# A change to a kernel

A Trainium2 kernel in Tile. Each change is traced through the code before it is run; then its result is given, and at the end why.

## The inputs

From the reference program:

~~~python
D_MODEL = 2048
BATCH = 1
SEQ = 256
DEPTH = 2
N_MIXERS = 4
HEAD_DIM = 128
N_HEADS = D_MODEL // HEAD_DIM
N_KV_HEADS = 4
GROUP = N_HEADS // N_KV_HEADS
INNER = N_HEADS * HEAD_DIM
KV_WIDTH = N_KV_HEADS * HEAD_DIM
IDX_HEADS = 16
IDX_DIM = 64
DSA_TOPK = 256
MOBA_BLOCK = 256
MOBA_TOPK = 3
RET_HEADS = 8
RET_QK_DIM = D_MODEL // RET_HEADS
RET_V_DIM = 2 * RET_QK_DIM
RET_INNER = RET_HEADS * RET_V_DIM
RET_CHUNK = 128
Q_BLOCK = 128
ROPE_THETA = 10000.0
EPS = 1e-6
NEG = -1e30
A_WIDTHS = (INNER, KV_WIDTH, KV_WIDTH, INNER, IDX_HEADS * IDX_DIM, IDX_DIM, IDX_HEADS)
B_WIDTHS = (INNER, KV_WIDTH, KV_WIDTH, INNER)
C_WIDTHS = (RET_HEADS * RET_QK_DIM, RET_HEADS * RET_QK_DIM, RET_INNER, RET_INNER)
D_WIDTHS = (INNER, INNER, INNER, INNER, N_HEADS)
DEPTH_2 = 1
N_MEM = 256
MIX_W = D_MODEL // 2
GLA_HEADS = 4
GLA_DV = MIX_W // GLA_HEADS
GLA_DK = GLA_DV // 2
GLA_RANK = 16
GLA_TAU = 16.0
GLA_CHUNK = 64
SB_HEADS = 8
SB_DH = MIX_W // SB_HEADS
SB_BLOCK = 128
def setup_inputs(seed=0):
    out = dict(first_inputs(seed))
    for name, value in second_inputs(seed + 1).items():
        if name != "x":
            out[name + "_2"] = value
    return out
def setup_inputs(seed=0):
    import zlib
    import numpy as np
    out = dict(_drawn_inputs(seed))
    spreads = {}
    factors = {'a_q_norm': 8.0,
     'a_k_norm': 8.0,
     'b_norm': 8.0,
     'b_q_norm': 8.0,
     'b_k_norm': 8.0,
     'attn_norm_2': 9.866,
     'gla_b_a_2': 4.2,
     'gla_out_norm_2': 64.0,
     'sb_q_norm_2': 200.0,
     'sb_k_norm_2': 200.0,
     'mem_norm_2': 108.352,
     'mem_q_norm_2': 26.526,
     'mem_k_norm_2': 94.482,
     'ffn_norm_2': 32.421}
    for name, (base, spread) in spreads.items():
        noise = np.random.default_rng([zlib.crc32(name.encode()), seed]).standard_normal(out[name].shape)
        drawn = base * np.exp(spread * noise) if base else spread * noise
        out[name] = __import__('jax').numpy.asarray(drawn.astype(out[name].dtype))
    for name, factor in factors.items():
        out[name] = (out[name] * factor).astype(out[name].dtype)
    return out
~~~

## The kernel

This version passes the check below. Parts that the changes do not touch are left out, as marked.

~~~python
from contextlib import ExitStack
import numpy as np
import concourse.bass as bass
import concourse.tile as tile
from concourse import mybir
from concourse._compat import with_exitstack
F32 = mybir.dt.float32
F32R = mybir.dt.float32r
I32 = mybir.dt.int32
AF = mybir.ActivationFunctionType
OP = mybir.AluOpType
AX = mybir.AxisListType
P = 128
T = 256
NT = 2
D = 2048
KG = 2
EPS = 1e-6
NEG = -1e30
C_ID, C_COS, C_SIN, C_COS6, C_SIN6, C_CB = 0, 128, 384, 640, 768, 896
C_A = 1152
C_STRICT, C_NLATER, C_NONES, C_CUM, C_SFX, C_GM, C_IND = 0, 128, 256, 384, 512, 640, 768
C_B = 770
@with_exitstack
def two_blocks_kernel(ctx: ExitStack, tc: tile.TileContext, x_t, x_n, mem_t, mem_n, wa_in, wa_out,
                      wb_in, wb_out, w2_in, w_kv, w_br_gla, w_br_sb, w_br_mem, w_o, w_gu, w_down,
                      gcol, grow, w2b, const_a, const_b, out):
    nc = tc.nc
    cp = ctx.enter_context(tc.tile_pool(name="cp", bufs=1))
    wp = ctx.enter_context(tc.tile_pool(name="wp", bufs=1))
    up = ctx.enter_context(tc.tile_pool(name="up", bufs=1))
    pl = ctx.enter_context(tc.tile_pool(name="pl", bufs=4, space=bass.MemoryType.PSUM))
    pt = ctx.enter_context(tc.tile_pool(name="pt", bufs=2, space=bass.MemoryType.PSUM))
    pa = ctx.enter_context(tc.tile_pool(name="pa", bufs=2, space=bass.MemoryType.PSUM))
    def lin_ps():
        return pl.tile([P, 512], F32, name="lin")
    def tp_ps():
        return pt.tile([P, 512], F32, name="tp")
    def at_ps():
        return pa.tile([P, 512], F32, name="at")
    X = cp.tile([P, NT, D], F32, name="X")
    gc = cp.tile([P, 80], F32, name="gc")
    cid = cp.tile([P, P], F32, name="cid")
    neghalf = cp.tile([P, 16], F32, name="neghalf")
    nc.gpsimd.dma_start(gc, gcol)
    nc.gpsimd.dma_start(cid, const_a[:, C_ID:C_ID + P])
    nc.vector.memset(neghalf, -0.5)
    def unit(i):
        return up.tile([P, 2, 8, T], F32R, name=f"u{i}")
    def sl(t, n=P):
        return slice(t * n, t * n + n)
    def piece(w, k0, c0, n):
        raw = wp.tile([P, KG, 512], F32, name="raw", bufs=5)
        hi = wp.tile([P, KG, 512], F32R, name="hi", bufs=3)
        lo = wp.tile([P, KG, 512], F32R, name="lo", bufs=3)
        nc.sync.dma_start(raw[:, :, :n],
                          w[k0 * P:(k0 + KG) * P, c0:c0 + n].rearrange("(k p) n -> p k n", p=P))
        nc.scalar.copy(hi[:, :, :n], raw[:, :, :n])
        nc.vector.tensor_sub(lo[:, :, :n], raw[:, :, :n], hi[:, :, :n].bitcast(F32))
        return hi, lo
    def linear(units, w, c0, n, k0=0, nk=16, hook=None):
        ps = [lin_ps() for _ in range(NT)]
        for g in range(nk // KG):
            if hook is not None:
                hook(g * KG)
            hi, lo = piece(w, k0 + g * KG, c0, n)
            for j in range(KG):
                kt = g * KG + j
                u, s = units[kt // 8], kt % 8
                for t in range(NT):
                    xh, xl = u[:, 0, s, sl(t)], u[:, 1, s, sl(t)]
                    nc.tensor.matmul(ps[t][:, :n], xh, hi[:, j, :n], start=(kt == 0), stop=False)
                    nc.tensor.matmul(ps[t][:, :n], xh, lo[:, j, :n], start=False, stop=False)
                    nc.tensor.matmul(ps[t][:, :n], xl, hi[:, j, :n], start=False, stop=(kt == nk - 1))
        return ps
    def split(u, s0, n, cols, src):
        hi = u[:, 0, s0:s0 + n, cols]
        nc.scalar.copy(hi, src)
        nc.vector.tensor_sub(u[:, 1, s0:s0 + n, cols], src, hi.bitcast(F32))
    def split_gain(u, s, cols, src, g):
        hi = u[:, 0, s, cols]
        nc.scalar.activation(hi, src, AF.Copy, scale=g)
        nc.vector.scalar_tensor_tensor(u[:, 1, s, cols], src, g, hi.bitcast(F32),
                                       op0=OP.mult, op1=OP.subtract)
    def transposes(src, n=4):
        ps = tp_ps()
        for i in range(n):
            nc.tensor.transpose(ps[:, sl(i)], src[:, sl(i)], cid)
        return ps
    def split_t(units, kt0, t, src):
        ps = transposes(src)
        split(units[kt0 // 8], kt0 % 8, 4, sl(t), ps.rearrange("p (k q) -> p k q", k=4))
    def split_t_gain(units, kt0, t, src, gi):
        ps = transposes(src)
        for i in range(4):
            kt = kt0 + i
            split_gain(units[kt // 8], kt % 8, sl(t), ps[:, sl(i)], gc[:, gi * 16 + kt:gi * 16 + kt + 1])
    def power(pool, dst, src, scale, n, tag):
        v = pool.tile([P, 16], F32, name=f"v_{tag}", tag="pv", bufs=4)
        nc.vector.tensor_scalar(v[:, :n], src, scale, EPS, op0=OP.mult, op1=OP.add)
        nc.gpsimd.tensor_tensor(dst, v[:, :n], neghalf[:, :n], op=OP.pow)
    def square_sum(pool, src, w, dst):
        scr = pool.tile([P, 512], F32, name="scr")
        nc.scalar.activation(scr[:, :w], src, AF.Square, accum_out=dst)
    def layer_rstd(pool, ss, name):
        r = cp.tile([P, NT], F32, name=name)
        m = pool.tile([P, NT], F32, name="m_" + name)
        nc.vector.reduce_sum(out=m, in_=ss, axis=AX.X)
        power(pool, r, m, 1.0 / D, NT, name)
        return r
    def out_proj(pool, units, w, gi, next_units, name, k0=0, nk=16):
        ss = cp.tile([P, NT, 4], F32, name="ss_" + name)
        for c in range(4):
            cs = sl(c, 512)
            ps = linear(units, w, c * 512, 512, nk=nk)
            for t in range(NT):
                nc.vector.tensor_add(X[:, t, cs], ps[t], X[:, t, cs])
                split_t_gain(next_units, 4 * c, t, X[:, t, cs], gi)
                square_sum(pool, X[:, t, cs], 512, ss[:, t, c:c + 1])
        return layer_rstd(pool, ss, "r_" + name)
    def hv(ap, h):
        return ap.rearrange("p (h d) -> p h d", h=h)
    with tc.tile_pool(name="ab", bufs=1) as ab:
        ca = ab.tile([P, C_A - P], F32, name="ca")
        nc.gpsimd.dma_start(ca, const_a[:, P:])
        gr = ab.tile([P, 4, P], F32, name="gr")
        nc.gpsimd.dma_start(gr, grow[:, :512].rearrange("p (g d) -> p g d", g=4))
        def cc(off, n):
            return ca[:, off - P:off - P + n]
# ... lines 130 to 134 left out
        def rope_tables(gi):
            ct = ab.tile([P, NT, P], F32, name=f"ct{gi % 2}", tag=f"ct{gi % 2}")
            st = ab.tile([P, NT, P], F32, name=f"st{gi % 2}", tag=f"st{gi % 2}")
            g = gr[:, gi]
            nc.gpsimd.tensor_tensor(ct, cos, g[:, None, :].to_broadcast([P, NT, P]), op=OP.mult)
            for lo, hi in ((0, 64), (64, 0)):
                nc.gpsimd.tensor_tensor(st[:, :, lo:lo + 64], sin[:, :, lo:lo + 64],
                                        g[:, None, hi:hi + 64].to_broadcast([P, NT, 64]), op=OP.mult)
            return ct, st
        def rope_heads(ps, t, tabs):
            ct, st = tabs
            v = hv(ps, 4)
            ta = ab.tile([P, 4, P], F32, name="ta", bufs=2)
            tb = ab.tile([P, 4, P], F32, name="tb", bufs=2)
            nc.vector.tensor_mul(ta, v, ct[:, t][:, None, :].to_broadcast([P, 4, P]))
            for lo, hi in ((0, 64), (64, 0)):
                nc.vector.tensor_mul(tb[:, :, lo:lo + 64], v[:, :, hi:hi + 64],
                                     st[:, t, lo:lo + 64][:, None, :].to_broadcast([P, 4, 64]))
            nc.vector.tensor_tensor(ta, ta, tb, op=OP.add)
            return ta
        def head_scales(ps, rs, t, mul):
            ss = ab.tile([P, 4], F32, name="hss", bufs=4)
            for h in range(4):
                square_sum(ab, ps[:, sl(h)], P, ss[:, h:h + 1])
            v = ab.tile([P, 4], F32, name="hsv", bufs=4)
            s = ab.tile([P, 4], F32, name="hs", bufs=4)
            nc.vector.tensor_scalar(v, ss, rs[:, t:t + 1], rs[:, t:t + 1], op0=OP.mult, op1=OP.mult)
            power(ab, v, v, 1.0 / P, 4, "hs")
            nc.vector.tensor_scalar(s, v, rs[:, t:t + 1], mul, op0=OP.mult, op1=OP.mult)
            return s
        def k_consume(ps, rs, tabs, kT):
            for t in range(NT):
                s = head_scales(ps[t], rs, t, 1.0)
                rot = rope_heads(ps[t], t, tabs)
                kn = ab.tile([P, 512], F32, name="kn", tag="sg", bufs=2)
                nc.vector.tensor_tensor(hv(kn, 4), rot, s[:, :, None].to_broadcast([P, 4, P]), op=OP.mult)
                tp = transposes(kn)
                nc.scalar.copy(kT[:, :, sl(t)], hv(tp, 4))
        def attention(g, ps, rs, tabs, kT, vS, bias):
            qT = ab.tile([P, 4, T], F32, name="qT", bufs=2)
            og = ab.tile([P, NT, 512], F32, name="og", bufs=2)
            sq = []
            for t in range(NT):
                sq.append(head_scales(ps[t], rs, t, P ** -0.5))
                rot = rope_heads(ps[t], t, tabs)
                tp = transposes(rot.rearrange("p h d -> p (h d)"))
                nc.scalar.copy(qT[:, :, sl(t)], hv(tp, 4))
            for t in range(NT):
                w = P * (t + 1)
                sp = ab.tile([P, 4, T], F32, name="sp", bufs=2)
                mx = ab.tile([P, 4], F32, name="mx", bufs=2)
                nb = ab.tile([P, 4], F32, name="nb", bufs=2)
                sm = ab.tile([P, 4], F32, name="sm", bufs=2)
                ri = ab.tile([P, 4], F32, name="ri", bufs=2)
                per = 512 // w
                for h0 in range(0, 4, per):
                    s_ps = at_ps()
                    for j in range(per):
                        h = h0 + j
                        nc.tensor.matmul(s_ps[:, sl(j, w)], qT[:, h, sl(t)], kT[:, g, :w],
                                         start=True, stop=True)
                    for j in range(per):
                        h = h0 + j
                        nc.vector.tensor_tensor_reduce(sp[:, h, :w], s_ps[:, sl(j, w)], bias[t], 1.0, -3e38,
                                                       OP.add, OP.max, mx[:, h:h + 1])
                nc.vector.scalar_tensor_tensor(nb, mx, -1.0, sq[t], op0=OP.mult, op1=OP.mult)
                for h in range(4):
                    nc.scalar.activation(sp[:, h, :w], sp[:, h, :w], AF.Exp, bias=nb[:, h:h + 1],
                                         scale=sq[t][:, h:h + 1], accum_out=sm[:, h:h + 1])
                nc.vector.reciprocal(ri, sm)
                pT = []
                for b in range(t + 1):
                    tp = tp_ps()
                    for h in range(4):
                        nc.tensor.transpose(tp[:, sl(h)], sp[:, h, sl(b)], cid)
                    pb = ab.tile([P, 4, P], F32, name="pT", bufs=3)
                    nc.scalar.copy(pb, hv(tp, 4))
                    pT.append(pb)
                o_ps = at_ps()
                for h in range(4):
                    for b in range(t + 1):
                        nc.tensor.matmul(o_ps[:, sl(h)], pT[b][:, h], vS[:, b, sl(g)],
                                         start=(b == 0), stop=(b == t))
                nc.vector.tensor_mul(hv(og[:, t], 4), hv(o_ps, 4), ri[:, :, None].to_broadcast([P, 4, P]))
            return og
        def gated(ps, rs, og, units, g):
            for t in range(NT):
                sg = ab.tile([P, 512], F32, name="sg", bufs=2)
                nc.scalar.activation(sg, ps[t], AF.Silu, scale=rs[:, t:t + 1])
                nc.vector.tensor_tensor(sg, sg, og[:, t], op=OP.mult)
                split_t(units, 4 * g, t, sg)
        def k_part(h_units, w_in, rs, tk, hook=None, after=None):
            kT = ab.tile([P, 4, T], F32, name="kT")
            ps = linear(h_units, w_in, 2048, 512, hook=hook)
            if after is not None:
                after()
            k_consume(ps, rs(), tk(), kT)
            return kT
        def v_part(h_units, w_in, rs):
            vS = ab.tile([P, NT, 512], F32, name="vS")
            ps = linear(h_units, w_in, 2560, 512)
            for t in range(NT):
                nc.scalar.activation(vS[:, t], ps[t], AF.Copy, scale=rs[:, t:t + 1])
            return vS
        def groups(h_units, o_units, w_in, rs, tq, kT, vS, bias):
            for g in range(4):
                ps = linear(h_units, w_in, g * 512, 512)
                og = attention(g, ps, rs, tq, kT, vS, bias)
                ps = linear(h_units, w_in, 3072 + g * 512, 512)
                gated(ps, rs, og, o_units, g)
        hA = [unit(0), unit(1)]
        oA = [unit(2), unit(3)]
        def load_x(kt):
            if kt % 4:
                return
            raw = wp.tile([P, 4, T], F32, name="xraw", tag="raw", bufs=5)
            nc.sync.dma_start(raw, x_t[kt * P:(kt + 4) * P, :].rearrange("(k p) t -> p k t", p=P))
            for j in range(4):
                k = kt + j
                split_gain(hA[k // 8], k % 8, slice(0, T), raw[:, j], gc[:, k:k + 1])
        state = {}
        def load_x_rows():
            ssx = ab.tile([P, NT, 4], F32, name="ssx")
            for t in range(NT):
                nc.sync.dma_start(X[:, t], x_n[sl(t)])
                for j in range(4):
                    square_sum(ab, X[:, t, sl(j, 512)], 512, ssx[:, t, j:j + 1])
            state["rA"] = layer_rstd(ab, ssx, "rA")
        kT = k_part(hA, wa_in, lambda: state["rA"], lambda: rope_tables(1), hook=load_x, after=load_x_rows)
        rA = state["rA"]
        with tc.tile_pool(name="ix", bufs=1) as ix:
            kiT = ix.tile([P, T], F32, name="kiT")
            wi = ix.tile([P, NT, 16], F32, name="wi")
            acc = ix.tile([P, NT, T], F32, name="acc")
            def rope_idx(ps, n, t):
                v = hv(ps[:, :n * 64], n)
                ta = ab.tile([P, 6, 64], F32, name="ita", tag="ta", bufs=2)
                tb = ab.tile([P, 6, 64], F32, name="itb", tag="tb", bufs=2)
                r = rA[:, t:t + 1]
                nc.vector.scalar_tensor_tensor(ta[:, :n], v, r, cos6[:, t][:, None, :].to_broadcast([P, n, 64]),
                                               op0=OP.mult, op1=OP.mult)
                for lo, hi in ((0, 32), (32, 0)):
                    nc.vector.scalar_tensor_tensor(
                        tb[:, :n, lo:lo + 32], v[:, :, hi:hi + 32], r,
                        sin6[:, t, lo:lo + 32][:, None, :].to_broadcast([P, n, 32]), op0=OP.mult, op1=OP.mult)
                return ta, tb
            def scores(ps_pair, heads):
                n = len(heads)
                qiT = ix.tile([P, 3, T], F32, name="qiT", bufs=2)
                for t in range(NT):
                    ta, tb = rope_idx(ps_pair[t], n, t)
                    nc.vector.tensor_tensor(ta[:, :n], ta[:, :n], tb[:, :n], op=OP.add)
                    tp = transposes(ta.rearrange("p h d -> p (h d)"), n // 2)
                    nc.scalar.copy(qiT[:, :n // 2, sl(t)], hv(tp[:, :n * 64], n // 2))
                for p in range(n // 2):
                    banks = [at_ps() for _ in range(2)]
                    for t in range(NT):
                        for j in range(2):
                            nc.tensor.matmul(banks[j][:, t * P:t * P + P * (t + 1)], qiT[sl(j, 64), p, sl(t)],
                                             kiT[sl(j, 64), :P * (t + 1)], start=True, stop=True)
                    for j in range(2):
                        h = heads[2 * p + j]
                        rel = ix.tile([P, 384], F32, name="rel", bufs=2)
                        nc.scalar.activation(rel, banks[j][:, :384], AF.Relu)
                        for t in range(NT):
                            w = P * (t + 1)
                            src, wh = rel[:, t * P:t * P + w], wi[:, t, h:h + 1]
                            if h == 12:
                                nc.vector.tensor_scalar(acc[:, t, :w], src, wh, None, op0=OP.mult)
                            else:
                                nc.vector.scalar_tensor_tensor(acc[:, t, :w], src, wh, acc[:, t, :w],
                                                               op0=OP.mult, op1=OP.add)
            ps = linear(hA, wa_in, 5888, 336)
            for t in range(NT):
# ... lines 309 to 311 left out
                kk = ix.tile([P, 2, 64], F32, name="kk", bufs=2)
# ... lines 313 to 321 left out
            def dsa_bias():
                bias = []
                for t in range(NT):
                    w = P * (t + 1)
                    s = acc[:, t, :w]
                    causal = cb[:, T - w:]
                    m8 = ix.tile([P, 8], F32, name="m8", bufs=2)
                    nc.vector.tensor_add(s, s, causal)
                    for _ in range(8):
                        nc.vector.max(out=m8, in_=s)
                        nc.vector.match_replace(out=s, in_to_replace=m8, in_values=s, imm_value=-3e38)
                    b = ab.tile([P, T], F32, name=f"bias{t}")
                    nc.vector.tensor_scalar(b[:, :w], s, -2e38, NEG, op0=OP.is_gt, op1=OP.mult)
                    nc.vector.tensor_add(b[:, :w], b[:, :w], causal)
                    bias.append(b[:, :w])
                return bias
            vS = v_part(hA, wa_in, rA)
            groups(hA, oA, wa_in, rA, rope_tables(0), kT, vS, dsa_bias())
        hB = [unit(0), unit(1)]
        rB = out_proj(ab, oA, wa_out, 1, hB, "B")
        oB = [unit(2), unit(3)]
        kT = k_part(hB, wb_in, lambda: rB, lambda: rope_tables(3))
        vS = v_part(hB, wb_in, rB)
        groups(hB, oB, wb_in, rB, rope_tables(2), kT, vS, [cb[:, P:], cb])
        h2 = [unit(0), unit(1)]
        r2 = out_proj(ab, oB, wb_out, 2, h2, "2")
    ub = ctx.enter_context(tc.tile_pool(name="ub", bufs=1))
    sbT = ub.tile([P, 2, 8, T], F32R, name="u4")
    with tc.tile_pool(name="mx", bufs=1) as mp:
        cB = mp.tile([P, C_B], F32, name="cB")
        nc.gpsimd.dma_start(cB, const_b)
        def k4(shape, name):
            return mp.tile(shape, F32, name=name, tag="k4", bufs=8)
        def k2(shape, name):
            return mp.tile(shape, F32, name=name, tag="k2", bufs=6)
        def k6(shape, name):
            return mp.tile(shape, F32, name=name, tag="k6", bufs=2)
        g2 = k2([P, 512], "g2")
        g3 = k2([P, 256], "g3")
        nc.gpsimd.dma_start(g3, grow[:, 512:768])
        nc.gpsimd.dma_start(g2, grow[:, 768:1280])
        gsb = mp.tile([P, P], F32, name="gsb")
        gmem = mp.tile([P, 256], F32, name="gmem")
        nc.gpsimd.tensor_tensor(gsb, g3[:, 0:128], g3[:, 128:256], op=OP.mult)
        nc.gpsimd.tensor_tensor(gmem, g2[:, 0:256], g2[:, 256:512], op=OP.mult)
        strict = cB[:, C_STRICT:C_STRICT + P]
        nlater = cB[:, C_NLATER:C_NLATER + P]
        nones = cB[:, C_NONES:C_NONES + P]
        cum = cB[:, C_CUM:C_CUM + P]
        sfx = cB[:, C_SFX:C_SFX + P]
        gmask = cB[:, C_GM:C_GM + P].bitcast(I32)
        ind = cB[:, C_IND:C_IND + 2]
        def scales(ps, rs, t, n, w, mul):
            ss = mp.tile([P, 4], F32, name="ss", bufs=4)
            for h in range(n):
                square_sum(mp, ps[:, sl(h, w)], w, ss[:, h:h + 1])
            v = mp.tile([P, 4], F32, name="sv", bufs=4)
            s = mp.tile([P, 4], F32, name="s", bufs=4)
            r = rs[:, t:t + 1]
            nc.vector.tensor_scalar(v[:, :n], ss[:, :n], r, r, op0=OP.mult, op1=OP.mult)
            power(mp, v[:, :n], v[:, :n], 1.0 / w, n, "s")
            nc.vector.tensor_scalar(s[:, :n], v[:, :n], r, mul, op0=OP.mult, op1=OP.mult)
            return s[:, :n]
        def normed(ps, s, n, w, gain=None):
            y = k2([P, 512], "nrm")
            nc.vector.tensor_mul(hv(y, n), hv(ps, n), s[:, :, None].to_broadcast([P, n, w]))
            if gain is not None:
                nc.vector.tensor_tensor(hv(y, n), hv(y, n), gain[:, None, :].to_broadcast([P, n, w]), op=OP.mult)
            return y
        def to_t(dst, t, src):
            tp = transposes(src)
            nc.scalar.copy(dst[:, :, sl(t)], hv(tp, 4))
        def scaled(dst, ps, rs):
            for t in range(NT):
                nc.scalar.activation(dst[:, t], ps[t], AF.Copy, scale=rs[:, t:t + 1])
        for half in range(2):
            kT = k4([P, 4, T], "skT")
            qT = k4([P, 4, T], "sqT")
            vS = k4([P, NT, 512], "svS")
            ps = linear(h2, w2_in, 4112 + half * 512, 512)
            for t in range(NT):
                s = scales(ps[t], r2, t, 4, P, 1.0)
                to_t(kT, t, normed(ps[t], s, 4, P, gsb))
            ps = linear(h2, w2_in, 5136 + half * 512, 512)
            scaled(vS, ps, r2)
            ps = linear(h2, w2_in, 3088 + half * 512, 512)
            for t in range(NT):
                s = scales(ps[t], r2, t, 4, P, P ** -0.5)
                to_t(qT, t, normed(ps[t], s, 4, P))
            Z = k6([P, 4, 3, P], "Z")
            E = k6([P, 4, 3, P], "E")
            fl = lambda ap: ap.rearrange("p b q -> p (b q)")
            for h in range(4):
                z = at_ps()
                nc.tensor.matmul(z[:, 0:256], kT[:, h, 0:128], qT[:, h, :], start=True, stop=True)
                nc.tensor.matmul(z[:, 256:384], kT[:, h, 128:256], qT[:, h, 128:256], start=True, stop=True)
                nc.scalar.activation(fl(E[:, h]), z[:, :384], AF.Abs)
                nc.vector.tensor_copy(fl(Z[:, h]), z[:, :384])
            Ef, Zf = (a.rearrange("p h b q -> p (h b q)") for a in (E, Z))
            nc.scalar.activation(Ef, Ef, AF.Exp, scale=-1.0)
            nc.scalar.activation(Ef, Ef, AF.Ln, bias=1.0)
            m2 = strict[:, None, :].to_broadcast([P, 2, P])
            for h in range(4):
                s = fl(E[:, h])
# ... lines 426 to 428 left out
                r = at_ps()
                nc.tensor.matmul(r[:, 0:256], nlater, s[:, 0:256], start=True, stop=False)
                nc.tensor.matmul(r[:, 128:256], nones, s[:, 256:384], start=False, stop=True)
                nc.tensor.matmul(r[:, 256:384], nlater, s[:, 256:384], start=True, stop=True)
                nc.vector.tensor_add(fl(Z[:, h]), r[:, :384], fl(Z[:, h]))
            for h in range(4):
# ... lines 435 to 437 left out
                o = at_ps()
                nc.tensor.matmul(o[:, 0:256], vS[:, 0, sl(h)], af[:, 0:256], start=True, stop=False)
                nc.tensor.matmul(o[:, 128:256], vS[:, 1, sl(h)], af[:, 256:384], start=False, stop=True)
                split(sbT, half * 4 + h, 1, slice(0, T), o[:, 0:256][:, None, :])
        memI = [unit(2), unit(3)]
        def load_mem(kt):
            if kt % 4:
                return
            raw = wp.tile([P, 4, T], F32, name="mraw", tag="raw", bufs=5)
            nc.sync.dma_start(raw, mem_t[kt * P:(kt + 4) * P, :].rearrange("(k p) t -> p k t", p=P))
            for j in range(4):
                k = kt + j
                split_gain(memI[k // 8], k % 8, slice(0, T), raw[:, j], gc[:, 48 + k:49 + k])
        ssm = mp.tile([P, NT, 2], F32, name="ssm")
        for t in range(NT):
            for j in range(2):
                raw = wp.tile([P, 1024], F32, name="nraw", tag="raw", bufs=5)
                nc.sync.dma_start(raw, mem_n[sl(t), sl(j, 1024)])
                nc.scalar.activation(raw, raw, AF.Square, accum_out=ssm[:, t, j:j + 1])
        rM = layer_rstd(mp, ssm, "rM")
        mkT = [k4([P, 4, T], "mkT") for _ in range(2)]
        mvS = [k4([P, NT, 512], "mvS") for _ in range(2)]
        for half in range(2):
            ps = linear(memI, w_kv, half * 512, 512, hook=load_mem if half == 0 else None)
            for t in range(NT):
                s = scales(ps[t], rM, t, 2, 256, 1.0)
                to_t(mkT[half], t, normed(ps[t], s, 2, 256, gmem))
        for half in range(2):
            ps = linear(memI, w_kv, 1024 + half * 512, 512)
            scaled(mvS[half], ps, rM)
        memT = unit(2)
        for half in range(2):
            ps = linear(h2, w2_in, 6160 + half * 512, 512)
            qT = k4([P, 4, T], "sqT")
            pT = k4([P, 4, T], "mpT")
            for t in range(NT):
                s = scales(ps[t], r2, t, 2, 256, 256 ** -0.5)
                y = k2([P, 512], "nrm")
                nc.scalar.copy(y, ps[t])
                to_t(qT, t, y)
                sc = at_ps()
                for h in range(2):
# ... lines 480 to 482 left out
                mx = mp.tile([P, 2], F32, name="mmx", bufs=2)
                nb = mp.tile([P, 2], F32, name="mnb", bufs=2)
                sm = mp.tile([P, 2], F32, name="msm", bufs=2)
                ri = mp.tile([P, 2], F32, name="mri", bufs=2)
# ... lines 487 to 497 left out
            for h in range(2):
                o = at_ps()
                for k in range(2):
                    vc = slice(h * 256 + k * P, h * 256 + k * P + P)
                    for m in range(2):
                        nc.tensor.matmul(o[:, sl(k, 256)], mvS[half][:, m, vc], pT[:, 2 * h + m, :],
                                         start=(m == 0), stop=(m == 1))
                split(memT, (half * 2 + h) * 2, 2, slice(0, T), hv(o, 2))
        glaT = unit(3)
        gaT = k2([17, T], "gaT")
        nc.vector.memset(gaT, 1.0)
        w2s = k2([17, 512], "w2s")
        nc.gpsimd.dma_start(w2s, w2b)
        def silu_gate(ps, c0, n):
            ggla = k2([P, 512], "ggla")
            nc.gpsimd.dma_start(ggla[:, :n], grow[:, 1280 + c0 % 256:1280 + c0 % 256 + n])
            sg = []
            for t in range(NT):
                s = k2([P, 384], "sgr")
                nc.scalar.activation(s[:, :n], ps[t][:, :n], AF.Silu, scale=r2[:, t:t + 1])
                nc.vector.tensor_mul(s[:, :n], s[:, :n], ggla[:, :n])
                sg.append(s)
            return sg
        ps = linear(h2, w2_in, 2816, 272)
        sg3 = silu_gate(ps, 768, 256)
        dec = mp.tile([P, 4, 4], F32, name="dec")
        eb = k6([P, NT, 512], "eb")
        enb = k6([P, NT, 512], "enb")
        kd = k4([P, NT, 512], "kd")
        ls = k4([P, NT, 512], "ls")
        for t in range(NT):
            ga = mp.tile([P, 16], F32, name="ga", bufs=2)
            nc.vector.tensor_scalar(ga, ps[t][:, 256:272], r2[:, t:t + 1], None, op0=OP.mult)
            tp = tp_ps()
            nc.tensor.transpose(tp[:16, :P], ga, cid)
            nc.vector.tensor_copy(gaT[:16, sl(t)], tp[:16, :P])
        ups = []
# ... lines 535 to 539 left out
        nc.scalar.activation(ls, ls, AF.Exp, scale=-1.0)
# ... lines 541 to 555 left out
        r2q = mp.tile([P, NT], F32, name="r2q")
        nc.vector.tensor_scalar(r2q, r2, P ** -0.5, None, op0=OP.mult)
        keT = k4([P, 4, T], "skT")
        ps = linear(h2, w2_in, 512, 512)
# ... lines 560 to 565 left out
        for half in range(2):
# ... lines 567 to 570 left out
            for n in range(3):
                t, rows = n // 2, sl(n % 2, 64)
                u_ps = at_ps()
                for j in range(2):
                    h = half * 2 + j
                    nc.tensor.matmul(u_ps[:, sl(j, 256)], kd[rows, t, sl(h)], v[rows, t, sl(j, 256)],
                                     start=True, stop=True)
                for j in range(2):
                    h = half * 2 + j
                    if n == 0:
                        nc.vector.tensor_copy(S[0][:, h], u_ps[:, sl(j, 256)])
                    else:
                        nc.vector.scalar_tensor_tensor(S[n][:, h], S[n - 1][:, h], dec[:, h, n:n + 1],
                                                       u_ps[:, sl(j, 256)], op0=OP.mult, op1=OP.add)
        ps = linear(h2, w2_in, 0, 512)
        qeT = k4([P, 4, T], "sqT")
        sT = k6([P, 4, NT, P], "sT")
        nc.gpsimd.memset(sT, 0.0)
        for t in range(NT):
            nc.vector.scalar_tensor_tensor(eb[:, t], ps[t], r2q[:, t:t + 1], eb[:, t], op0=OP.mult, op1=OP.mult)
            to_t(qeT, t, eb[:, t])
        on = [k4([P, NT, 512], "on") for _ in range(2)]
        for h in range(4):
            s_ps = at_ps()
            for t in range(NT):
                nc.tensor.matmul(s_ps[:, sl(t)], keT[:, h, sl(t)], qeT[:, h, sl(t)], start=True, stop=True)
            for t in range(NT):
                nc.vector.copy_predicated(sT[:, h, t], gmask, s_ps[:, sl(t)])
        for h in range(4):
            vh = sl(h % 2, 256)
            for t in range(NT):
                o = at_ps()
                o = o[:, :256]
                for n in range(2):
                    r = sl(n, 64)
                    c = 2 * t + n
                    nc.tensor.matmul(o[r], sT[:, h, t, r], gv[h // 2][:, t, vh], start=True, stop=(c == 0))
                    if c:
                        nc.tensor.matmul(o[r], qeT[:, h, sl(c, 64)], S[c - 1][:, h], start=False, stop=True)
                ss = mp.tile([P, 1], F32, name="oss", bufs=4)
                ro = mp.tile([P, 1], F32, name="oro", bufs=4)
                square_sum(mp, o, 256, ss)
                power(mp, ro, ss, 1.0 / 256, 1, "o")
                nc.vector.tensor_scalar(on[h // 2][:, t, vh], o, ro, None, op0=OP.mult)
        def gla_out(c0, n, sg):
            for t in range(NT):
                for k in range(n // P):
                    c = c0 + k * P
                    nc.vector.tensor_mul(on[c // 512][:, t, c % 512:c % 512 + P],
                                         on[c // 512][:, t, c % 512:c % 512 + P], sg[t][:, sl(k)])
                tp = tp_ps()
                for k in range(n // P):
                    c = c0 + k * P
                    nc.tensor.transpose(tp[:, sl(k)], on[c // 512][:, t, c % 512:c % 512 + P], cid)
                split(glaT, c0 // P, n // P, sl(t), hv(tp[:, :n], n // P))
        gla_out(768, 256, sg3)
        for c0 in (0, 384):
            ps = linear(h2, w2_in, 2048 + c0, 384)
            gla_out(c0, 384, silu_gate(ps, c0, 384))
    with tc.tile_pool(name="mg", bufs=1) as mg:
        mer = [mg.tile([P, 2, 8, T], F32R, name=f"mer{i}") for i in range(2)]
        for c in range(4):
            m = [mg.tile([P, 512], F32, name=f"m{t}", bufs=2) for t in range(NT)]
            for i, (u, w, b) in enumerate(((memT, w_br_mem, 2), (sbT, w_br_sb, 1), (glaT, w_br_gla, 0))):
                ps = linear(h2, w2_in, 7184 + b * D + c * 512, 512)
                sg = []
                for t in range(NT):
                    g = mg.tile([P, 512], F32, name="mgs", bufs=4)
# ... lines 639 to 651 left out
        DFF = 5632
        NCH = DFF // 512
        def gate_up(c, u, s0):
            ps = linear(hF, w_gu, c * 512, 512)
            sg = []
            for t in range(NT):
                g = mg.tile([P, 512], F32, name="mgs", bufs=4)
                nc.scalar.activation(g, ps[t], AF.Silu, scale=rF[:, t:t + 1])
                sg.append(g)
            ps = linear(hF, w_gu, DFF + c * 512, 512)
            for t in range(NT):
                nc.vector.scalar_tensor_tensor(sg[t], ps[t], rF[:, t:t + 1], sg[t], op0=OP.mult, op1=OP.mult)
                split_t([u], s0, t, sg[t])
        def down(u, c0, nch, last):
            for c in range(4):
                cs = sl(c, 512)
                ps = linear([u], w_down, c * 512, 512, k0=c0 * 4, nk=4 * nch)
                for t in range(NT):
                    nc.vector.tensor_add(X[:, t, cs], ps[t], X[:, t, cs])
                    if last:
                        nc.sync.dma_start(out[sl(t), cs], X[:, t, cs])
        groups = [(c, min(2, NCH - c)) for c in range(0, NCH, 2)]
        pend = None
        for i, (c0, n) in enumerate(groups):
            u = ub.tile([P, 2, 8, T], F32R, name="u4") if i % 3 == 0 else unit(1 + i % 3)
# ... lines 677 to 682 left out
def _constants():
    pos = np.arange(T, dtype=np.float32)[:, None]
    cos, sin = [], []
    for d in (128, 64):
        e = -np.arange(0, d, 2, dtype=np.float32) / np.float32(d)
        ang = (pos * (10000.0 ** e.astype(np.float64)).astype(np.float32)).astype(np.float64)
        c, s = np.cos(ang).astype(np.float32), np.sin(ang).astype(np.float32)
        cos.append(np.concatenate([c, c], 1))
        sin.append(np.concatenate([-s, s], 1))
    i = np.arange(P)
    fold = lambda a: a.reshape(NT, P, -1).transpose(1, 0, 2).reshape(P, -1)
    causal = np.where(i[None, :] <= i[:, None], 0.0, NEG)
    ca = np.concatenate([np.eye(P), fold(cos[0]), fold(sin[0]), fold(cos[1]), fold(sin[1]),
                         np.zeros((P, P)), causal], 1).astype(np.float32)
    r, c = i[:, None], i[None, :]
    same = (r // 64) == (c // 64)
    cb = np.concatenate([
        (r < c) * 1.0,
        (r > c) * -1.0,
        -np.ones((P, P)),
        (same & (r <= c)) / 16.0,
        (same & (r > c)) / 16.0,
        (same & (r <= c)) * 1.0,
        (r // 64 == np.arange(2)[None, :]) / 16.0,
    ], 1).astype(np.float32)
    return ca, cb
def _layout(inputs):
    f = lambda n: np.asarray(inputs[n])
    gains = np.stack([f("a_norm")[0], f("b_norm")[0], f("attn_norm_2")[0], f("mem_norm_2")[0],
                      f("ffn_norm_2")[0]])
# ... lines 713 to 718 left out
    arrays = {
        "x_t": x.T, "x_n": x, "mem_t": mem.T, "mem_n": mem,
        "wa_in": f("a_w_in")[0], "wa_out": f("a_w_out")[0],
        "wb_in": f("b_w_in")[0], "wb_out": f("b_w_out")[0],
# ... lines 723 to 730 left out
def kernel(**inputs):
    import concourse.bacc as _bacc
    from concourse.bass_utils import run_bass_kernel_spmd as _run
    arrays = _layout(inputs)
    nc = _bacc.Bacc("TRN2", target_bir_lowering=False, num_devices=1)
    args = {n: nc.dram_tensor(n, a.shape, mybir.dt.from_np(a.dtype), kind="ExternalInput").ap()
            for n, a in arrays.items()}
    args["out"] = nc.dram_tensor("out_0_dram", (T, D), F32, kind="ExternalOutput").ap()
    with tile.TileContext(nc, schedule_with_timeline_sim=True) as tc:
        two_blocks_kernel(tc, **args)
    r = _run(nc, [arrays], core_ids=[0])
    return np.asarray(r.results[0]["out_0_dram"]).reshape(1, T, D)
~~~

## The check

Each version is built for the chip and then run in the instruction-level simulator with its race detector on. The run must end, and the outputs must be finite and agree with the reference within bounds. A version can fail by a data race, a semaphore race, a deadlock, NaN or inf, wrong values, a read of memory that it has not written, or a refusal by the build. The simulator fills memory that was never written with NaN and refuses most reads of bytes that still belong to an earlier tile. Tile gives a tile its slot at its first write; tiles of one tag take their slots in the order in which the code first writes them, while other ready work may be reordered; a deadlock over slots is found when the kernel is built. The race detector takes semaphore waits and drains, with what follows from them, as order. Queue order serves between TensorE's matmuls and transposes, except in the row-tile case below; on another engine it does not order a compute instruction's write after an earlier compute instruction's read, whatever the distance. It also counts as data races, when nothing orders them, two engines on one PSUM bank and 32-partition quadrant, reads included; two matmuls from different row tiles of one tiling mode into one bank and quadrant; and two Pool instructions in which different Q7 cores both read or both write the same 16 partitions, the cores being counted from each operand's start partition. A wait on an engine's compute instruction covers its earlier compute instructions. Most reads of SBUF or PSUM bytes last written under another tensor's name are refused, padding included.

## Change 1, to the kernel above

~~~diff
--- before.py
+++ after.py
@@ -14,13 +14,14 @@
 T = 256
 NT = 2
 D = 2048
+KL = 4
 KG = 2
 EPS = 1e-6
 NEG = -1e30
 C_ID, C_COS, C_SIN, C_COS6, C_SIN6, C_CB = 0, 128, 384, 640, 768, 896
 C_A = 1152
-C_STRICT, C_NLATER, C_NONES, C_CUM, C_SFX, C_GM, C_IND = 0, 128, 256, 384, 512, 640, 768
-C_B = 770
+C_STRICT, C_NLATER, C_NONES, C_CUM, C_SFX, C_IND = 0, 128, 256, 384, 512, 640
+C_B = 642
 @with_exitstack
 def two_blocks_kernel(ctx: ExitStack, tc: tile.TileContext, x_t, x_n, mem_t, mem_n, wa_in, wa_out,
                       wb_in, wb_out, w2_in, w_kv, w_br_gla, w_br_sb, w_br_mem, w_o, w_gu, w_down,
@@ -49,29 +50,34 @@
         return up.tile([P, 2, 8, T], F32R, name=f"u{i}")
     def sl(t, n=P):
         return slice(t * n, t * n + n)
-    def piece(w, k0, c0, n):
-        raw = wp.tile([P, KG, 512], F32, name="raw", bufs=5)
-        hi = wp.tile([P, KG, 512], F32R, name="hi", bufs=3)
-        lo = wp.tile([P, KG, 512], F32R, name="lo", bufs=3)
-        nc.sync.dma_start(raw[:, :, :n],
-                          w[k0 * P:(k0 + KG) * P, c0:c0 + n].rearrange("(k p) n -> p k n", p=P))
-        nc.scalar.copy(hi[:, :, :n], raw[:, :, :n])
-        nc.vector.tensor_sub(lo[:, :, :n], raw[:, :, :n], hi[:, :, :n].bitcast(F32))
-        return hi, lo
-    def linear(units, w, c0, n, k0=0, nk=16, hook=None):
+    def piece(w, k0, nk, c0, n):
+        raw = wp.tile([P, KL, 512], F32, name="raw", bufs=3)
+        nc.sync.dma_start(raw[:, :nk, :n],
+                          w[k0 * P:(k0 + nk) * P, c0:c0 + n].rearrange("(k p) n -> p k n", p=P))
+        for j in range(0, nk, KG):
+            m = min(KG, nk - j)
+            hi = wp.tile([P, KG, 512], F32R, name="hi", bufs=4)
+            lo = wp.tile([P, KG, 512], F32R, name="lo", bufs=4)
+            src = raw[:, j:j + m, :n]
+            nc.scalar.copy(hi[:, :m, :n], src)
+            nc.vector.tensor_sub(lo[:, :m, :n], src, hi[:, :m, :n].bitcast(F32))
+            for i in range(m):
+                yield k0 + j + i, hi[:, i, :n], lo[:, i, :n]
+    def linear(units, w, c0, n, k0=0, nk=16, pieces=None, hook=None):
         ps = [lin_ps() for _ in range(NT)]
-        for g in range(nk // KG):
+        k = k0
+        for m in pieces or [KL] * (nk // KL):
             if hook is not None:
-                hook(g * KG)
-            hi, lo = piece(w, k0 + g * KG, c0, n)
-            for j in range(KG):
-                kt = g * KG + j
+                hook(k, m)
+            for kk, hi, lo in piece(w, k, m, c0, n):
+                kt = kk - k0
                 u, s = units[kt // 8], kt % 8
                 for t in range(NT):
                     xh, xl = u[:, 0, s, sl(t)], u[:, 1, s, sl(t)]
-                    nc.tensor.matmul(ps[t][:, :n], xh, hi[:, j, :n], start=(kt == 0), stop=False)
-                    nc.tensor.matmul(ps[t][:, :n], xh, lo[:, j, :n], start=False, stop=False)
-                    nc.tensor.matmul(ps[t][:, :n], xl, hi[:, j, :n], start=False, stop=(kt == nk - 1))
+                    nc.tensor.matmul(ps[t][:, :n], xh, hi, start=(kt == 0), stop=False)
+                    nc.tensor.matmul(ps[t][:, :n], xh, lo, start=False, stop=False)
+                    nc.tensor.matmul(ps[t][:, :n], xl, hi, start=False, stop=(kt == nk - 1))
+            k += m
         return ps
     def split(u, s0, n, cols, src):
         hi = u[:, 0, s0:s0 + n, cols]
@@ -100,7 +106,7 @@
         nc.vector.tensor_scalar(v[:, :n], src, scale, EPS, op0=OP.mult, op1=OP.add)
         nc.gpsimd.tensor_tensor(dst, v[:, :n], neghalf[:, :n], op=OP.pow)
     def square_sum(pool, src, w, dst):
-        scr = pool.tile([P, 512], F32, name="scr")
+        scr = pool.tile([P, 256 if pool.name == "mx" else 512], F32, name="scr")
         nc.scalar.activation(scr[:, :w], src, AF.Square, accum_out=dst)
     def layer_rstd(pool, ss, name):
         r = cp.tile([P, NT], F32, name=name)
@@ -171,8 +177,8 @@
                 tp = transposes(kn)
                 nc.scalar.copy(kT[:, :, sl(t)], hv(tp, 4))
         def attention(g, ps, rs, tabs, kT, vS, bias):
-            qT = ab.tile([P, 4, T], F32, name="qT", bufs=2)
-            og = ab.tile([P, NT, 512], F32, name="og", bufs=2)
+            qT = ab.tile([P, 4, T], F32, name="qT")
+            og = ab.tile([P, NT, 512], F32, name="og")
             sq = []
             for t in range(NT):
                 sq.append(head_scales(ps[t], rs, t, P ** -0.5))
@@ -223,9 +229,9 @@
                 nc.scalar.activation(sg, ps[t], AF.Silu, scale=rs[:, t:t + 1])
                 nc.vector.tensor_tensor(sg, sg, og[:, t], op=OP.mult)
                 split_t(units, 4 * g, t, sg)
-        def k_part(h_units, w_in, rs, tk, hook=None, after=None):
+        def k_part(h_units, w_in, rs, tk, pieces=None, hook=None, after=None):
             kT = ab.tile([P, 4, T], F32, name="kT")
-            ps = linear(h_units, w_in, 2048, 512, hook=hook)
+            ps = linear(h_units, w_in, 2048, 512, pieces=pieces, hook=hook)
             if after is not None:
                 after()
             k_consume(ps, rs(), tk(), kT)
@@ -243,24 +249,22 @@
                 ps = linear(h_units, w_in, 3072 + g * 512, 512)
                 gated(ps, rs, og, o_units, g)
         hA = [unit(0), unit(1)]
-        oA = [unit(2), unit(3)]
-        def load_x(kt):
-            if kt % 4:
-                return
-            raw = wp.tile([P, 4, T], F32, name="xraw", tag="raw", bufs=5)
-            nc.sync.dma_start(raw, x_t[kt * P:(kt + 4) * P, :].rearrange("(k p) t -> p k t", p=P))
-            for j in range(4):
-                k = kt + j
-                split_gain(hA[k // 8], k % 8, slice(0, T), raw[:, j], gc[:, k:k + 1])
+        xr = up.tile([P, 16, T], F32, name="xr", tag="u2")
+        first = [1, 1, 2, 4, 4, 4]
+        def load_x(k0, m):
+            nc.sync.dma_start(xr[:, k0:k0 + m], x_t[k0 * P:(k0 + m) * P, :].rearrange("(k p) t -> p k t", p=P))
+            for k in range(k0, k0 + m):
+                split_gain(hA[k // 8], k % 8, slice(0, T), xr[:, k], gc[:, k:k + 1])
         state = {}
         def load_x_rows():
             ssx = ab.tile([P, NT, 4], F32, name="ssx")
             for t in range(NT):
-                nc.sync.dma_start(X[:, t], x_n[sl(t)])
+                tc.keep_in_program_order(nc.sync.dma_start(X[:, t], x_n[sl(t)]))
                 for j in range(4):
                     square_sum(ab, X[:, t, sl(j, 512)], 512, ssx[:, t, j:j + 1])
             state["rA"] = layer_rstd(ab, ssx, "rA")
-        kT = k_part(hA, wa_in, lambda: state["rA"], lambda: rope_tables(1), hook=load_x, after=load_x_rows)
+        kT = k_part(hA, wa_in, lambda: state["rA"], lambda: rope_tables(1), pieces=first,
+                    hook=load_x, after=load_x_rows)
         rA = state["rA"]
         with tc.tile_pool(name="ix", bufs=1) as ix:
             kiT = ix.tile([P, T], F32, name="kiT")
@@ -280,7 +284,7 @@
                 return ta, tb
             def scores(ps_pair, heads):
                 n = len(heads)
-                qiT = ix.tile([P, 3, T], F32, name="qiT", bufs=2)
+                qiT = ix.tile([P, 3, T], F32, name="qiT")
                 for t in range(NT):
                     ta, tb = rope_idx(ps_pair[t], n, t)
                     nc.vector.tensor_tensor(ta[:, :n], ta[:, :n], tb[:, :n], op=OP.add)
@@ -336,6 +340,7 @@
                     bias.append(b[:, :w])
                 return bias
             vS = v_part(hA, wa_in, rA)
+            oA = [unit(2), unit(3)]
             groups(hA, oA, wa_in, rA, rope_tables(0), kT, vS, dsa_bias())
         hB = [unit(0), unit(1)]
         rB = out_proj(ab, oA, wa_out, 1, hB, "B")
@@ -351,9 +356,9 @@
         cB = mp.tile([P, C_B], F32, name="cB")
         nc.gpsimd.dma_start(cB, const_b)
         def k4(shape, name):
-            return mp.tile(shape, F32, name=name, tag="k4", bufs=8)
+            return mp.tile(shape, F32, name=name, tag="k4", bufs=7)
         def k2(shape, name):
-            return mp.tile(shape, F32, name=name, tag="k2", bufs=6)
+            return mp.tile(shape, F32, name=name, tag="k2", bufs=4)
         def k6(shape, name):
             return mp.tile(shape, F32, name=name, tag="k6", bufs=2)
         g2 = k2([P, 512], "g2")
@@ -369,7 +374,7 @@
         nones = cB[:, C_NONES:C_NONES + P]
         cum = cB[:, C_CUM:C_CUM + P]
         sfx = cB[:, C_SFX:C_SFX + P]
-        gmask = cB[:, C_GM:C_GM + P].bitcast(I32)
+        gmask = cum.bitcast(I32)
         ind = cB[:, C_IND:C_IND + 2]
         def scales(ps, rs, t, n, w, mul):
             ss = mp.tile([P, 4], F32, name="ss", bufs=4)
@@ -394,6 +399,17 @@
         def scaled(dst, ps, rs):
             for t in range(NT):
                 nc.scalar.activation(dst[:, t], ps[t], AF.Copy, scale=rs[:, t:t + 1])
+        memI = [unit(2), unit(3)]
+        def load_mem(k0):
+            raw = wp.tile([P, 8, T], F32, name="mraw", tag="raw", bufs=3)
+            nc.sync.dma_start(raw, mem_t[k0 * P:(k0 + 8) * P, :].rearrange("(k p) t -> p k t", p=P))
+            for k in range(k0, k0 + 8):
+                split_gain(memI[k // 8], k % 8, slice(0, T), raw[:, k - k0], gc[:, 48 + k:49 + k])
+        ssm = mp.tile([P, NT, 1], F32, name="ssm")
+        def load_mem_rows(t):
+            raw = wp.tile([P, D], F32, name="nraw", tag="raw", bufs=3)
+            nc.sync.dma_start(raw, mem_n[sl(t)])
+            nc.scalar.activation(raw, raw, AF.Square, accum_out=ssm[:, t])
         for half in range(2):
             kT = k4([P, 4, T], "skT")
             qT = k4([P, 4, T], "sqT")
@@ -402,8 +418,10 @@
             for t in range(NT):
                 s = scales(ps[t], r2, t, 4, P, 1.0)
                 to_t(kT, t, normed(ps[t], s, 4, P, gsb))
+            load_mem(8 * half)
             ps = linear(h2, w2_in, 5136 + half * 512, 512)
             scaled(vS, ps, r2)
+            load_mem_rows(half)
             ps = linear(h2, w2_in, 3088 + half * 512, 512)
             for t in range(NT):
                 s = scales(ps[t], r2, t, 4, P, P ** -0.5)
@@ -439,26 +457,11 @@
                 nc.tensor.matmul(o[:, 0:256], vS[:, 0, sl(h)], af[:, 0:256], start=True, stop=False)
                 nc.tensor.matmul(o[:, 128:256], vS[:, 1, sl(h)], af[:, 256:384], start=False, stop=True)
                 split(sbT, half * 4 + h, 1, slice(0, T), o[:, 0:256][:, None, :])
-        memI = [unit(2), unit(3)]
-        def load_mem(kt):
-            if kt % 4:
-                return
-            raw = wp.tile([P, 4, T], F32, name="mraw", tag="raw", bufs=5)
-            nc.sync.dma_start(raw, mem_t[kt * P:(kt + 4) * P, :].rearrange("(k p) t -> p k t", p=P))
-            for j in range(4):
-                k = kt + j
-                split_gain(memI[k // 8], k % 8, slice(0, T), raw[:, j], gc[:, 48 + k:49 + k])
-        ssm = mp.tile([P, NT, 2], F32, name="ssm")
-        for t in range(NT):
-            for j in range(2):
-                raw = wp.tile([P, 1024], F32, name="nraw", tag="raw", bufs=5)
-                nc.sync.dma_start(raw, mem_n[sl(t), sl(j, 1024)])
-                nc.scalar.activation(raw, raw, AF.Square, accum_out=ssm[:, t, j:j + 1])
         rM = layer_rstd(mp, ssm, "rM")
         mkT = [k4([P, 4, T], "mkT") for _ in range(2)]
         mvS = [k4([P, NT, 512], "mvS") for _ in range(2)]
         for half in range(2):
-            ps = linear(memI, w_kv, half * 512, 512, hook=load_mem if half == 0 else None)
+            ps = linear(memI, w_kv, half * 512, 512)
             for t in range(NT):
                 s = scales(ps[t], rM, t, 2, 256, 1.0)
                 to_t(mkT[half], t, normed(ps[t], s, 2, 256, gmem))
@@ -589,7 +592,7 @@
         for t in range(NT):
             nc.vector.scalar_tensor_tensor(eb[:, t], ps[t], r2q[:, t:t + 1], eb[:, t], op0=OP.mult, op1=OP.mult)
             to_t(qeT, t, eb[:, t])
-        on = [k4([P, NT, 512], "on") for _ in range(2)]
+        on = [k6([P, NT, 512], "on0"), k4([P, NT, 512], "on1")]
         for h in range(4):
             s_ps = at_ps()
             for t in range(NT):
@@ -702,7 +705,6 @@
         -np.ones((P, P)),
         (same & (r <= c)) / 16.0,
         (same & (r > c)) / 16.0,
-        (same & (r <= c)) * 1.0,
         (r // 64 == np.arange(2)[None, :]) / 16.0,
     ], 1).astype(np.float32)
     return ca, cb
~~~

### Trace

1. Hunks, in order.
- Constants: `KL = 4` added; `C_GM` dropped, `C_IND` 640, `C_B` 642.
- `piece`/`linear`: `raw` becomes [P,4,512] with 3 slots; `hi`/`lo` get 4 slots each; `piece` is now a generator; `pieces` list and `hook(k, m)`.
- `scr`: 256 wide in pool "mx".
- `qT`, `og`, `qiT`: one slot each.
- `xr` under tag "u2", filled by chunks; `oA` created after `v_part`; `keep_in_program_order` on the `X` loads.
- `k4` 8 to 7 slots, `k2` 6 to 4.
- `gmask` reads `cum`.
- Memory loads moved into the `half` loop; `ssm` is [P,2,1].
- `on[0]` moves to tag "k6"; one block of `_constants` removed.

2. Constants. The new list is strict, nlater, nones, cum, sfx, each 128 columns, then two of `ind`: 5·128+2 = 642, with `ind` at 640. `cB` loads all of `const_b`, so every slice is in bounds. Is the mask the same? The removed block was `same & (r <= c)`, and `cum` is that divided by 16. The bits of 0.0625 are nonzero and those of 0.0 are zero, so the predicate's support is unchanged.

3. `linear`, first user: `first = [1,1,2,4,4,4]` sums to 16. Trip 0: `hook(0,1)`, then `raw[:, :1]`; j=0, m=min(2,1)=1, yields k=0. Trip 2: k=2, m=2, yields 2 and 3. Trip 5: k=12, two pairs, yields 12 to 15. `start` fires at kt=0 only and `stop` at kt=15. The generator's `m` is its own local, so `k += m` uses the caller's. In `down`, k0=c0·4 and nk is 4 or 8; `kt = kk - k0` restarts at 0 and indexes `units[0]`. Every chunk is a multiple of 4 there. Does a partial chunk read unwritten bytes? Each read of `raw` stays within `:nk`, and each matmul reads `hi[:, i]` with i < m. Written bytes only.

4. `raw` and `hi` slots. A `raw` tile is released after two copy/subtract pairs, and each pair's `hi`/`lo` after its 12 matmuls. Four slots hold two whole chunks, and nothing in a chunk needs a later chunk. The rotation cannot cycle.

5. `xr` is [P,16,256] fp32 = 16384 bytes, equal to a unit [P,2,8,256]. Chunk DMA writes `k0:k0+m` before `split_gain` reads exactly those k. The next tile of "u2" is `oA[0]`, first written in `gated`, far after the last `split_gain`. Both `xr` and `oA` are read under their own names. The page does not describe `keep_in_program_order`; it is given a DMA instruction and, by its name, adds order only. It remains an unknown of the builder.

6. Single-slot `qT`, `og`, `qiT`. For g=1, `qT` waits for g=0's score matmuls, and `og` waits for `gated` of g=0. Neither old reader depends on g=1: the gate's `linear` needs two of the four "lin" banks, while the waiting g=1 query accumulators hold the other two at most. `qiT` waits for the previous call's matmuls into at-banks, drained by the `Relu`. These serialise without a cycle.

7. Memory loads. `memI = unit(2), unit(3)` follows `oB` in tags u2/u3, whose reads end in `out_proj` "2". `load_mem(0)` fills unit 2, all k 0 to 7; `load_mem(8)` fills unit 3. All are in the `half` loop, before `linear(memI, ...)`. Gains `48 + k` match the earlier ones. `mraw` is 8·256·4 = 8192 bytes and `nraw` 2048·4 = 8192, the same as `raw`. `ssm[:, t]` is [P,1], written for t=0 and 1; `layer_rstd` reduces the length-1 axis to [P,2]. Right shape and sum, since the accumulation now spans 2048 elements at once. `memT = unit(2)` still follows all `linear(memI)` calls.

8. `k4` with 7. Shared stage: three per half, earlier half released. Memory stage: two `mkT`, two `mvS`, `sqT`, `mpT` = 6; in half 1 the new `sqT` is the seventh, and the new `mpT` waits for an old tile whose readers are independent. GLA: `ls`, `kd`, `keT`, then `v` twice, and `S`. The allocations of `v` and `S` are left out; if all are k4, `kd`, `keT`, two `v`, three `S` = 7, `ls` being released earlier. `qeT` then takes `kd`'s slot, since `kd`'s last read is the state matmuls; `on1`, first written at h=2, takes `keT`'s, last read in the `s_ps` loop. It fits exactly.

9. `k6` with two slots: `eb`, `enb`, then `sT`, then `on0`. `sT` needs `enb`'s slot; `enb`'s use is in the left-out lines around `keT`, ahead of the query step. `on0` is first written by the first `tensor_scalar`, after `to_t(qeT, t, eb[:, t])`, the last use of `eb`. Even if both were waited on, no reader of `eb` needs `on0`. In `gla_out`, `on[c // 512]` names the right tile.

10. `k2` with four: the tight place. First writes: `gaT`, `w2s`, `ggla`, `sgr` for t=0 fill all four. `sgr` for t=1 needs a fifth. `ggla` cannot go, as `nc.vector.tensor_mul(s[:, :n], s[:, :n], ggla[:, :n])` for t=1 reads it, and `sgr` 0 lives until `gla_out(768, ...)`. Does `gaT` or `w2s` free without it? `gaT`'s path is `ga` from `ps[t][:, 256:272]`, a transpose, a copy to `gaT[:16]`, then the left-out `ups` lines. Its slot was taken at the memset. None of the printed parts reads `sgr` 1, and other ready work may be reordered ahead. `ups` presumably reads `gaT` and `w2s` into PSUM; even with two "lin" banks for it, `ps` holds the other two. So slots return and `sgr` 1 proceeds. Afterwards `sg3` holds two, leaving two until `gla_out(768)`; then `ggla` and two `sgr` make three, and with the next call's tiles waiting on the previous `gla_out`, which is earlier in the code. No printed cycle.

11. `scr` in "mx": widths used are 128 and 256 (`scales`, `square_sum(mp, o, 256, ss)`). The 512-wide call in `out_proj` carries another pool's name, `ab` in the printed calls. In bounds.

12. Space, limit 224−16, about 208 KiB, as the Trainium skill's SBUF page gives. cp: 16384+320+512+64 plus small, about 17536. up 65536. wp 3·8192+4·4096+4·4096 = 57344. Sum 140416. With `ub` 16384: 156800, leaving about 56,000. "mx": cB 2592, k4 28672, k2 8192, k6 12288, gsb and gmem 1536, scr 1024, pv 256, remaining small tiles about 1184: 55744. That leaves some 300 bytes, with left-out lines able to hold small tiles. "ab"+"ix": about 58400 + 10450 = 68850 against about 72,400. "mg": 32768+8192+8192+2048 and little more, about 51500 against about 56,000. All printed sums fit; the "mx" one is close enough to stay a doubt.

13. Forecast. No certain fault was found: values, flags, masks and bounds are preserved. The riskiest new access is `sgr` for t=1 with four "k2" slots, closed by `nc.vector.tensor_copy(gaT[:16, sl(t)], tp[:16, :P])` and its path not depending on it. Remaining doubts are a slot deadlock through left-out lines, and the thin "mx" space total. A pass is expected.

Verdict before the run: it passes the check (chance of passing: 80 in 100).

### Result

The version deadlocked.

~~~text
DeadlockException: Deadlock detected!
Tile sgr_8909 (needed by I-8910, InstActivation from kernel.py::520) is waiting for a slot of tag 'k2' of pool 'mx' (bufs=4); all of that tag's slots are held by gaT_8762, ggla_8904, sgr_8906, w2s_8764.
Tile lin_9124 (needed by I-9134, InstMatmult from kernel.py::77) is waiting for a slot of tag 'lin' (without tag= or offset=, a tile's tag is its name) of pool 'pl' (bufs=4); all of that tag's slots are held by lin_8767, lin_8966, lin_8967, lin_9123.
Tile hi_9195 (needed by I-9197, InstTensorCopy from kernel.py::62) is waiting for a slot of tag 'hi' (without tag= or offset=, a tile's tag is its name) of pool 'wp' (bufs=4); all of that tag's slots are held by hi_9127, hi_9143, hi_9161, hi_9177.
Tile raw_9315 (needed by I-9316, InstDMACopy from kernel.py::55) is waiting for a slot of tag 'raw' (without tag= or offset=, a tile's tag is its name) of pool 'wp' (bufs=3); all of that tag's slots are held by raw_9193, raw_9227, raw_9281.
If the tiles on a line above must be live at the same time, raise bufs= for their tag or give some of them another tag.
  line 741, in kernel: with tile.TileContext(nc, schedule_with_timeline_sim=True) as tc:
~~~

## Trying a fix

The first line of the message is `sgr` for t=1: with `k2` cut from 6 to 4 slots, `gaT`, `w2s`, `ggla` and the first `sgr` hold all. Its Silu is traced before `ga` reads the same `ps[1]`, and Tile orders two engines' accesses to one PSUM tile's bank, reads included. So Vector's `ga` for t=1 waits for that Silu. `gaT` cannot be completed, and its likely readers, the left-out `ups` lines, cannot release `gaT` or `w2s`. The `lin`, `hi` and `raw` lines are linears queued behind. Step 10 missed this read-read order. A repair can let the `ga` reads come first. A fifth slot costs 2048 bytes, where step 12 counts some 300 free, so `silu_gate` moves behind the `gaT` loop. No other printed `k2` place repeats this.

~~~diff
--- before.py
+++ after.py
@@ -523,5 +523,4 @@
             return sg
         ps = linear(h2, w2_in, 2816, 272)
-        sg3 = silu_gate(ps, 768, 256)
         dec = mp.tile([P, 4, 4], F32, name="dec")
         eb = k6([P, NT, 512], "eb")
@@ -535,4 +534,5 @@
             nc.tensor.transpose(tp[:16, :P], ga, cid)
             nc.vector.tensor_copy(gaT[:16, sl(t)], tp[:16, :P])
+        sg3 = silu_gate(ps, 768, 256)
         ups = []
         for t in range(NT):
~~~

Both `ga` reads now precede the Silus, so `gaT` is completed without `sgr`. Its likely readers in the left-out `ups` lines can then free a `k2` slot for the second `sgr`, with `ps` holding only two of four `lin` banks. No space is added. The risk is a `k2` or `lin` need in the left-out lines, or a later deadlock in `k4` or `k6` that this one hid; the printed counts fit, so a pass is likelier. Chance of passing: 82 in 100.

The patched version passed the check.

The run confirms that the cycle is gone and that no second fault stood behind it for this check; the patched version was not run on a chip. The patch cures the fault. It keeps all of change 1, four `k2` slots included. It gives up the Silus' place ahead of the `ga` reads. That the `ups` lines release `gaT`, and that the `lin`, `hi` and `raw` waits are queued behind, rest on left-out lines or id counts.

## Why change 1 failed

The rule that decides the case is Tile's ordering of two engines on one bank of a PSUM tile, reads included. Its reason stands on the Trainium skill's PSUM page: two engines on one bank and quadrant at once collide, reads against reads too. The message prints the slots but not this edge. In the kernel before the change, `bufs=6` held all five tiles, so the bank order could not close a cycle.

On a chip. The build stops while the instructions are being ordered, so no program exists and nothing reaches a chip.

The trace in hindsight. Step 10 reached the exact place and closed it wrongly. It said of `gaT`'s path: "None of the printed parts reads `sgr` 1, and other ready work may be reordered ahead." Only data through `sgr` was checked. The t=1 `ga` read was not ready work: `ps[t][:, :n]` with n=256 on ScalarE and `ps[t][:, 256:272]` on VectorE lie in one 2 KiB bank, and the Silu came first in the code. The same step concluded "So slots return", and step 13 repeated "its path not depending on it".

Step 4's "The rotation cannot cycle" is not contradicted: the `hi` and `raw` waits likely follow from the held `lin` banks. Step 13 kept a slot deadlock as a doubt, but attached it to left-out lines. Its other doubt, the thin "mx" space total of step 12, did not come true: the patched version passes with the same tiles.

To carry over. When a tag loses slots, list the tiles live together and, for each tile expected to free a slot, follow its writers through PSUM-bank ordering as well as through data: a read on another engine of the same bank waits for the earlier, slot-starved reader.
